# A change to a kernel

A Trainium2 kernel in Tile for eight cores. Each change is traced through the code before it is run; then its result is given, and at the end why.

## The inputs

From the reference program:

~~~python
D_MODEL = 1024
BATCH = 1
SEQ = 2048
DEPTH = 1
POOL_WIDTH = D_MODEL
POOL_GROUPS = 4
POOL_GROUP_WIDTH = POOL_WIDTH // POOL_GROUPS
POOL_WINDOWS = (2, 4, 8, 16)
GLA_HEADS = 4
GLA_KEY_WIDTH = D_MODEL // 2
GLA_VALUE_WIDTH = D_MODEL
GLA_HEAD_K = GLA_KEY_WIDTH // GLA_HEADS
GLA_HEAD_V = GLA_VALUE_WIDTH // GLA_HEADS
GLA_GATE_RANK = 16
GLA_GATE_NORMALIZER = 16.0
GLA_CHUNK = 64
N_BRANCHES = 2
RMS_EPS = 1e-6
IN_SPLITS = (POOL_WIDTH, POOL_WIDTH, GLA_KEY_WIDTH, GLA_KEY_WIDTH, GLA_VALUE_WIDTH, GLA_VALUE_WIDTH, GLA_GATE_RANK, GLA_GATE_RANK, D_MODEL, D_MODEL)
IN_WIDTH = sum(IN_SPLITS)
kernel_name = "hybrid_pool_gla_gated_block"
_drawn_inputs = setup_float32
def setup_float32(seed: int = 0) -> dict:
    key = jax.random.key(0)
    ks = jax.random.split(key, 20)
    def nrm(k, shape, scale):
        return jax.random.normal(k, shape, jnp.float32) * scale
    L = DEPTH
    return {
        "x": nrm(ks[0], (BATCH, SEQ, D_MODEL), 1.0),
        "c": nrm(ks[1], (BATCH, D_MODEL), 1.0),
        "w_ada": nrm(ks[2], (L, D_MODEL, 3 * D_MODEL), 0.5 * D_MODEL ** -0.5),
        "b_ada": nrm(ks[3], (L, 3 * D_MODEL), 0.02),
        "g_pre": 1.0 + nrm(ks[4], (L, D_MODEL), 0.02),
        "g_post": 1.0 + nrm(ks[5], (L, D_MODEL), 0.02),
        "w_in": nrm(ks[6], (L, D_MODEL, IN_WIDTH), D_MODEL ** -0.5),
        "pool_w": nrm(ks[7], (L, POOL_GROUPS, POOL_GROUP_WIDTH, POOL_GROUP_WIDTH), POOL_GROUP_WIDTH ** -0.5),
        "pool_scale": 1.0 + nrm(ks[8], (L, POOL_WIDTH), 0.02),
        "gk_up_fwd": nrm(ks[9], (L, GLA_GATE_RANK, GLA_KEY_WIDTH), GLA_GATE_RANK ** -0.5),
        "gk_bias_fwd": nrm(ks[10], (L, GLA_KEY_WIDTH), 0.02),
        "gk_up_bwd": nrm(ks[11], (L, GLA_GATE_RANK, GLA_KEY_WIDTH), GLA_GATE_RANK ** -0.5),
        "gk_bias_bwd": nrm(ks[12], (L, GLA_KEY_WIDTH), 0.02),
        "gla_norm_g": 1.0 + nrm(ks[13], (L, GLA_HEAD_V), 0.02),
        "w_proj_pool": nrm(ks[14], (L, POOL_WIDTH, D_MODEL), POOL_WIDTH ** -0.5),
        "w_proj_gla": nrm(ks[15], (L, GLA_VALUE_WIDTH, D_MODEL), GLA_VALUE_WIDTH ** -0.5),
        "w_out": nrm(ks[16], (L, D_MODEL, D_MODEL), D_MODEL ** -0.5),
    }
def setup_float32(seed=0):
    import zlib
    import numpy as np
    out = dict(_drawn_inputs(seed))
    spreads = {}
    factors = {'g_pre': 5.643,
     'g_post': 22.443,
     'pool_scale': 26.478,
     'gk_bias_fwd': 64.0,
     'gk_bias_bwd': 64.0,
     'gla_norm_g': 64.0}
    for name, (base, spread) in spreads.items():
        noise = np.random.default_rng([zlib.crc32(name.encode()), seed]).standard_normal(out[name].shape)
        drawn = base * np.exp(spread * noise) if base else spread * noise
        out[name] = jnp.asarray(drawn.astype(out[name].dtype))
    for name, factor in factors.items():
        out[name] = (out[name] * factor).astype(out[name].dtype)
    return out
def setup_inputs():
    return {k: jnp.asarray(v).astype(jnp.bfloat16) for k, v in setup_float32(0).items()}
~~~

## The kernel

This version passes the check below.

~~~python
import numpy as np
import concourse.bass as bass
from concourse import mybir
from concourse.libnrt import ArmIdentity
from concourse.kernels.custom_comms.operand import get_peer_info
F32 = mybir.dt.float32
BF = mybir.dt.bfloat16
U8 = mybir.dt.uint8
ALU = mybir.AluOpType
AF = mybir.ActivationFunctionType
ET = mybir.EngineType
GROUPS = [list(range(8))]
D = 1024
KT = 8
T = 256
WINDOWS = (2, 4, 8, 16)
O_PIN, O_PG, O_Q, O_K, O_V, O_GG, O_LF, O_LB, O_BP, O_BG = 0, 1024, 2048, 2560, 3072, 4096, 5120, 5136, 5152, 6176
PIECES = ((0, 0, 128), (1, 0, 64), (1, 64, 64))
GROUPED = ((1, 2, 4), (3, 5), (6, 7))
SEM_OF = tuple({q: 3 * i + j for j, qs in enumerate(GROUPED) for q in qs} for i in range(3))
LO, HI = slice(0, 512), slice(512, 1024)
HT_ORDER = (0, 1, 6, 4, 2, 3, 7, 5)
SYNC = mybir.DependencyInfo(mybir.DependencyClass.Sync, mybir.DependencyReason.DATA)
def input_shard_spec():
    eight = ("core_a", "core_b", "hbm")
    return {"x": (None, eight, None), "w_ada": (None, None, eight), "b_ada": (None, eight)}
def _edge_tables():
    tab = np.zeros((8, 4 * 16 + 16), dtype=np.float32)
    for r in range(8):
        for g, w in enumerate(WINDOWS):
            for e in range(16):
                pos = r * T + (e if e < 8 else T - 16 + e)
                cnt = min(pos + w // 2, 8 * T) - max(pos - w // 2, 0)
                tab[r, g * 16 + e] = w / cnt
        if r > 0:
            tab[r, 64 + r - 1] = 1.0
        if r < 7:
            tab[r, 72 + r + 1] = 1.0
    return tab
def kernel(tc, ins, outs):
    nc = tc.nc
    PE, ACT, DVE, POOL, SP = nc.tensor, nc.scalar, nc.vector, nc.gpsimd, nc.sync
    out = outs[0][0] if len(outs[0].shape) == 3 else outs[0][:, :]
    x = ins["x"][0]
    w_in = ins["w_in"][0].rearrange("(k p) n -> p k n", p=128)
    edge_dram = nc.inline_tensor(_edge_tables(), name="edge_tab")
    from contextlib import ExitStack
    es = ExitStack()
    with es:
        const = es.enter_context(tc.sbuf_pool(name="const", bufs=1))
        wpool = es.enter_context(tc.sbuf_pool(name="wpool", bufs=9))
        work = es.enter_context(tc.sbuf_pool(name="work", bufs=1))
        tmp = es.enter_context(tc.sbuf_pool(name="tmp", bufs=2))
        psum = es.enter_context(tc.psum_pool(name="psum", bufs=1))
        es.enter_context(tc.manual_schedule())
        def mm_ps(shape, dt=F32, name="mm"):
            return psum.tile(shape, dt, tag="mm", bufs=6, name=name)
        def aux_ps(shape, dt=F32, name="aux"):
            return psum.tile(shape, dt, tag="aux", bufs=2, name=name)
        ACT.preload_act_table_set("natural_log_exp_and_others")
        xt = const.tile([128, 2, D], BF, name="xt")
        SP.dma_start(out=xt[:, 0, :], in_=x[0:128, :])
        stage_c = const.tile([8, 128], BF, name="stage_c")
        SP.dma_start(out=stage_c[:], in_=ins["c"][0].rearrange("(r f) -> r f", f=128))
        SP.dma_start(out=xt[:, 1, :], in_=x[128:256, :])
        wada = work.tile([128, KT, 384], BF, tag="wada", name="wada")
        wada_src = ins["w_ada"][0].rearrange("(k p) n -> p k n", p=128)
        bada = const.tile([3, 128], BF, name="bada")
        for ks in (slice(0, 2), slice(2, 5), slice(5, 8)):
            SP.dma_start(out=wada[:, ks, :], in_=wada_src[:, ks, :])
            if ks.start == 0:
                SP.dma_start(out=bada[:], in_=ins["b_ada"][0].rearrange("(c p) -> c p", c=3))
        stage = const.tile([18, 128], BF, name="stage")
        SP.dma_start(out=stage[0:8, :], in_=ins["g_pre"][0].rearrange("(r f) -> r f", f=128))
        ones = const.tile([128, 128], BF, name="ones")
        DVE.memset(ones[:], 1.0)
        warm = const.tile([128, 512], BF, name="warm")
        DVE.memset(warm[:], 0.5)
        ident = const.tile([128, 128], BF, name="ident")
        POOL.affine_select(ident[:], ones[:], pattern=[[-1, 128]], compare_op=ALU.is_equal, fill=0.0, base=0, channel_multiplier=1)
        epsc = const.tile([128, 1], F32, name="epsc")
        DVE.memset(epsc[:], 1e-6)
        ss = const.tile([128, 5], F32, name="ss")
        rstd = const.tile([128, 3], F32, name="rstd")
        pair = const.tile([128, 128], F32, name="pair")
        pair_b = const.tile([128, 128], BF, name="pair_b")
        mean_w = const.tile([128, 128], BF, name="mean_w")
        DVE.memset(mean_w[:], 1.0 / 256.0)
        wlr = const.tile([128, KT, 32], BF, name="wlr")
        lr = const.tile([128, 2, 128], BF, name="lr")
        DVE.memset(lr[:], 1.0)
        lrT = const.tile([128, T], BF, name="lrT")
        gup = const.tile([128, 256], BF, name="gup")
        SP.dma_start(out=wlr[:], in_=w_in[:, :, O_LF:O_LF + 32])
        def load(key, c0):
            t = wpool.tile([128, KT, 256], BF, tag="w", name=f"{key}{c0}")
            return t, SP.dma_start(out=t[:], in_=ins[key][0].rearrange("(k p) n -> p k n", p=128)[:, :, c0:c0 + 256])
        def loads(key, c0, n):
            return [load(key, c0 + 256 * i)[0] for i in range(n)]
        wk = loads("w_in", O_K, 1)
        def gate_weights(d, what, n, row):
            for i in range(2):
                r0 = 64 * i + 32 * d + row
                SP.dma_start(out=gup[r0:r0 + n, :], in_=what[:, 256 * i:256 * i + 256])
        def gate_bias(d):
            gate_weights(d, ins[("gk_bias_fwd", "gk_bias_bwd")[d]], 1, 16)
        gate_weights(0, ins["gk_up_fwd"][0], 16, 0)
        gate_weights(1, ins["gk_up_bwd"][0], 16, 0)
        gate_bias(0)
        wps = mm_ps([128, 512], name="wps")
        def spin(n, cols=512):
            for _ in range(n):
                PE.matmul(wps[:, 0:cols], lhsT=ones[:], rhs=warm[:, 0:cols], start=True, stop=True)
        xT = [mm_ps([128, 4, 128], name=f"xT{j}") for j in range(4)]
        xn = work.tile([128, KT, T], BF, tag="asT", name="xn")
        diag = const.tile([128, 2, 128], BF, name="diag")
        junk = work.tile([128, 512], BF, name="junk")
        junk2 = work.tile([128, D], BF, tag="y1", name="junk2")
        bias = const.tile([128, 2], F32, name="bias")
        def x_squares(m):
            ACT.activation(junk[:, 0:512], xt[:, m, 0:512], AF.Square, accum_out=ss[:, 2 * m:2 * m + 1])
            DVE.scalar_tensor_tensor(junk2[:, 0:512], xt[:, m, 512:1024], 1.0, xt[:, m, 512:1024], op0=ALU.mult, op1=ALU.mult, accum_out=ss[:, 2 * m + 1:2 * m + 2])
            DVE.tensor_scalar(bias[:, m:m + 1], ss[:, 2 * m + 1:2 * m + 2], 1.0 / D, 1e-6, op0=ALU.mult, op1=ALU.add)
        def x_stats(m):
            ACT.activation(rstd[:, m:m + 1], ss[:, 2 * m:2 * m + 1], AF.Ln, scale=1.0 / D, bias=bias[:, m:m + 1])
            ACT.activation(rstd[:, m:m + 1], rstd[:, m:m + 1], AF.Exp, scale=-0.5)
        def x_transpose(m):
            for k in range(KT):
                PE.matmul(xT[2 * m + k // 4][:, k % 4, :], lhsT=xt[:, m, k * 128:(k + 1) * 128], rhs=diag[:, m, :], start=True, stop=True)
        def x_evac(m, engs):
            for half, eng in enumerate(engs):
                dst, src = xn[:, 4 * half:4 * half + 4, m * 128:(m + 1) * 128], xT[2 * m + half][:]
                if eng is ACT:
                    ACT.copy(dst, src)
                else:
                    DVE.tensor_copy(dst, src)
        ada = const.tile([128, 8, 3], F32, name="ada")
        adac = ada[:].rearrange("p r c -> p (r c)")
        seg = work.tile([128, 16, 65], F32, tag="p1", name="seg")
        g16 = [work.tile([128, 2, 16, 65], F32, tag=f"g16{d}", name=f"g16{d}") for d in range(2)]
        la = [g[:, 0] for g in g16]
        cum = [g[:, 1] for g in g16]
        tri_f = tmp.tile([128, 4, 128], BF, tag="tm1", bufs=5, name="tri_f")
        tri = const.tile([128, 4, 128], U8, name="tri")
        with tc.collective(replica_groups=GROUPS, shared_outs=[ada[:]], sems=1) as cc:
            POOL.memset(seg[:], 1.0)
            POOL.memset(seg[:, :, 0:1], 0.0)
            POOL.memset(la[0][:, :, 64:65], 0.0)
            POOL.memset(la[1][:, :, 0:1], 0.0)
            POOL.memset(tri_f[:], 1.0)
            POOL.affine_select(tri_f[:], tri_f[:], pattern=[[0, 4], [1, 128]], compare_op=ALU.is_ge, fill=0.0, base=0, channel_multiplier=-1)
            POOL.tensor_copy(tri[:], tri_f[:])
            for c in range(2):
                POOL.tensor_add(pair_b[:, 64 * c:64 * c + 64], ident[:, 0:64], ident[:, 64:128])
                POOL.tensor_copy(pair[:, 64 * c:64 * c + 64], ident[:, 0:64])
                POOL.tensor_add(pair[:, 64 * c:64 * c + 64], pair[:, 64 * c:64 * c + 64], ident[:, 64:128])
            spin(4)
            cps = aux_ps([128, 8], BF, name="cps")
            PE.transpose(cps[:], stage_c[:], ident[0:8, 0:8])
            spin(4)
            x_squares(0)
            ce = const.tile([128, 8], F32, name="ce")
            ACT.activation(ce[:], cps[:], AF.Exp, scale=-1.0)
            x_stats(0)
            DVE.tensor_scalar_add(ce[:], ce[:], 1.0)
            DVE.reciprocal(ce[:], ce[:])
            x_squares(1)
            x_stats(1)
            sc = const.tile([128, 8], BF, name="sc")
            DVE.tensor_mul(sc[:], ce[:], cps[:])
            adaps = mm_ps([128, 3], name="adaps")
            def ada_columns(ks):
                for c in range(3):
                    cs = slice(c * 128, (c + 1) * 128)
                    for k in ks:
                        PE.matmul(adaps[:, c:c + 1], lhsT=wada[:, k, cs], rhs=sc[:, k:k + 1], start=False, stop=(k == KT - 1 and c == 2))
            for m in range(2):
                DVE.tensor_scalar_mul(diag[:, m, :], ident[:], rstd[:, m:m + 1])
            x_transpose(0)
            PE.matmul(adaps[:], lhsT=bada[:], rhs=ident[0:3, 0:3], start=True, stop=False)
            ada_columns((0, 1))
            ada_columns((2, 3, 4))
            ada_columns((5, 6, 7))
            x_transpose(1)
            stps = aux_ps([128, 8], BF, name="stps")
            PE.transpose(stps[:], stage[0:8, :], ident[0:8, 0:8])
            ada_mine = const.tile([128, 3], F32, name="ada_mine")
            ada_ready = DVE.tensor_copy(ada_mine[:], adaps[:])
            (recv,) = cc.sems
            inc = cc.remote_dma_broadcast_einops(ada[:], ada_mine[:], remote_sem=recv, repeat="R p f -> S p R f")
            cc.wait_inc(recv, inc, acquire=[ada[:]])
        x_evac(0, (ACT, ACT))
        x_evac(1, (DVE, ACT))
        cols = const.tile([128, 18], F32, name="cols")
        DVE.tensor_copy(cols[:, 0:8], stps[:])
        spin(3)
        shift = adac[:, 0:8]
        gs = const.tile([128, 8], F32, name="gs")
        DVE.scalar_tensor_tensor(gs[:], adac[:, 8:16], 1.0, cols[:, 0:8], op0=ALU.add, op1=ALU.mult)
        hT = [const.tile([128, T], BF, name=f"hT{k}") for k in range(KT)]
        spin(2)
        for k in HT_ORDER:
            if k in (6, 7):
                ACT.activation(hT[k][:], xn[:, k, :], AF.Identity, bias=shift[:, k:k + 1], scale=gs[:, k:k + 1])
            else:
                eng = POOL if k in (4, 5) else DVE
                eng.tensor_scalar(hT[k][:], xn[:, k, :], gs[:, k:k + 1], shift[:, k:k + 1], op0=ALU.mult, op1=ALU.add)
        def own(k):
            return hT[k][:]
        def proj_pair(w, name):
            ps = mm_ps([128, 2, T], name=name)
            for i in range(2):
                for k in range(KT):
                    PE.matmul(ps[:, i, :], lhsT=w[:, k, i * 128:(i + 1) * 128], rhs=own(k), start=(k == 0), stop=(k == KT - 1))
            return ps
        t, dma = load("w_in", O_K + 256)
        tc.add_manual_dep(dma.ins, ada_ready.ins.name, SYNC, reason="the ada exchange goes first")
        wk.append(t)
        gate_bias(1)
        wpin = loads("w_in", O_PIN, 4)
        wv = loads("w_in", O_V, 4)
        edge = const.tile([128, 80], F32, name="edge")
        SP.dma_start(out=edge[:], in_=edge_dram[bass.ds(SP.partition_id(), 1), :].to_broadcast([128, 80]))
        SP.dma_start(out=stage[8:16, :], in_=ins["pool_scale"][0].rearrange("(r f) -> r f", f=128))
        SP.dma_start(out=stage[16:18, :], in_=ins["gla_norm_g"][0].rearrange("(r f) -> r f", f=128))
        wq = loads("w_in", O_Q, 2)
        ada_dram = nc.dram_tensor("gate_row", [1, D], F32)
        SP.dma_start(out=ada_dram[0].rearrange("(j p) -> p j", p=128), in_=adac[:, 16:24])
        gpost = const.tile([128, D], BF, name="gpost")
        SP.dma_start(out=gpost[:], in_=ins["g_post"][:, :].to_broadcast([128, D]))
        gg = const.tile([128, D], F32, name="gg")
        SP.dma_start(out=gg[:], in_=ada_dram[:, :].to_broadcast([128, D]))
        lrps = [aux_ps([128, 32], name=f"lrps{m}") for m in range(2)]
        kps0 = [mm_ps([128, T], name=f"kps0{i}") for i in range(2)]
        for k in HT_ORDER:
            first, last = k == HT_ORDER[0], k == HT_ORDER[-1]
            for m in range(2):
                PE.matmul(lrps[m][:], lhsT=hT[k][:, m * 128:(m + 1) * 128], rhs=wlr[:, k, :], start=first, stop=last)
            PE.matmul(kps0[0][:], lhsT=wk[0][:, k, 0:128], rhs=own(k), start=first, stop=last)
        for m in range(2):
            ACT.copy(lr[:, m, :].rearrange("p (i d c) -> p i d c", i=2, d=2)[:, :, :, 0:16],
                     lrps[m][:].rearrange("p (d c) -> p d c", d=2).unsqueeze(1).to_broadcast([128, 2, 2, 16]))
        kT = work.tile([128, 4, T], BF, tag="ke", bufs=1, name="kT")
        qT = work.tile([128, 4, T], BF, name="qT")
        def gate_logits():
            z = [[mm_ps([128, 2, T], name=f"z{d}{i}") for i in range(2)] for d in range(2)]
            for j in range(2):
                for d in range(2):
                    for i in range(2):
                        rows = slice(64 * i + 32 * d, 64 * i + 32 * d + 17)
                        PE.matmul(z[d][i][:, j, :], lhsT=gup[rows, j * 128:(j + 1) * 128], rhs=lrT[rows, :], start=True, stop=True)
            return [[t[:].rearrange("p a b -> p (a b)") for t in zd] for zd in z]
        az1 = work.tile([128, 2, 512], F32, tag="p12", name="az1")
        def log_decay(d, zs):
            azs = [tmp.tile([128, 512], F32, tag="az", name="az") if d == 0 else az1[:, i] for i in range(2)]
            for az, z in zip(azs, zs):
                ACT.activation(az[:], z, AF.Abs)
            for az in azs:
                ACT.activation(az[:], az[:], AF.Exp, scale=-1.0)
            for az in azs:
                ACT.activation(az[:], az[:], AF.Ln, bias=1.0)
            for i, (az, z) in enumerate(zip(azs, zs)):
                z3, az3 = z.rearrange("p (c t) -> p c t", t=64), az[:].rearrange("p (c t) -> p c t", t=64)
                DVE.scalar_tensor_tensor(la[d][:, 8 * i:8 * i + 8, d:d + 64], z3, 0.0, az3, op0=ALU.min, op1=ALU.subtract)
        Dc = const.tile([128, 2, 4, 4], F32, name="Dc")
        fA = const.tile([128, 2, 4, 2], F32, name="fA")
        fB = const.tile([128, 2, 4, 2], F32, name="fB")
        D12 = const.tile([128, 2, 4], F32, name="D12")
        tot = const.tile([128, 2, 4], F32, name="tot")
        ebig = [l[:, :, 0:64] for l in la]
        esml = [c[:, :, 0:64] for c in cum]
        def scan(d):
            DVE.tensor_tensor_scan(cum[d].rearrange("p a b -> p (a b)"), seg[:].rearrange("p a b -> p (a b)"),
                                   la[d].rearrange("p a b -> p (a b)"), 0.0, op0=ALU.mult, op1=ALU.add)
        def recentre(d):
            halves = cum[d].rearrange("p (g e) t -> p g e t", e=2)
            POOL.tensor_tensor(halves[:, :, 0, 0:64], halves[:, :, 0, 0:64], halves[:, :, 0, 64:65].to_broadcast([128, 8, 64]), op=ALU.subtract)
        def exps(d):
            ACT.activation(Dc[:, d].rearrange("p h c -> p (h c)"), cum[d][:, :, 64], AF.Exp, scale=1.0 / 16)
            ACT.activation(ebig[d], cum[d][:, :, 0:64], AF.Exp, scale=-1.0 / 16)
            ACT.activation(esml[d], cum[d][:, :, 0:64], AF.Exp, scale=1.0 / 16)
        def factors(d, eng):
            eng.tensor_mul(D12[:, d], Dc[:, d, :, 1], Dc[:, d, :, 2])
            eng.tensor_copy(fA[:, d, :, 1], Dc[:, d, :, 3])
            eng.tensor_mul(fA[:, d, :, 0], D12[:, d], Dc[:, d, :, 3])
            eng.tensor_copy(fB[:, d, :, 0], Dc[:, d, :, 0])
            eng.tensor_mul(fB[:, d, :, 1], D12[:, d], Dc[:, d, :, 0])
            eng.tensor_mul(tot[:, d], fB[:, d, :, 1], Dc[:, d, :, 3])
        def big(name):
            return work.tile([128, 4, T], BF, name=name)
        def c16(t):
            return t[:].rearrange("p h (c t) -> p (h c) t", c=4)
        def g8(t):
            return t[:].rearrange("p h (m t) -> p (h m) t", m=2)
        def core_scale(eng, dst, src, f):
            eng.tensor_tensor(g8(dst), g8(src), f.rearrange("p h m -> p (h m)").unsqueeze(2).to_broadcast([128, 8, 128]), op=ALU.mult)
        A = [big(f"A{d}") for d in range(2)]
        B = [big(f"B{d}") for d in range(2)]
        A256 = [big(f"A256{d}") for d in range(2)]
        B256 = [big(f"B256{d}") for d in range(2)]
        Ae = [work.tile([128, 4, 128], BF, name=f"Ae{d}") for d in range(2)]
        Bs = [work.tile([128, 4, 128], BF, name=f"Bs{d}") for d in range(2)]
        def project_k(ps, w, i):
            for k in range(KT):
                PE.matmul(ps, lhsT=w[:, k, i * 128:(i + 1) * 128], rhs=own(k), start=(k == 0), stop=(k == KT - 1))
        project_k(kps0[1][:], wk[0], 1)
        for i in range(2):
            DVE.tensor_copy(kT[:, i, :], kps0[i][:])
        lrtp = aux_ps([128, T], BF, name="lrtp")
        for m in range(2):
            PE.transpose(lrtp[:, m * 128:(m + 1) * 128], lr[:, m, :], ident[:])
        ACT.copy(lrT[:], lrtp[:])
        kps1 = mm_ps([128, 2, T], name="kps1")
        project_k(kps1[:, 0, :], wk[1], 0)
        zs = gate_logits()
        project_k(kps1[:, 1, :], wk[1], 1)
        DVE.tensor_copy(kT[:, 2:4, :], kps1[:])
        log_decay(0, zs[0])
        scan(0)
        recentre(0)
        log_decay(1, zs[1])
        scan(1)
        rec = const.tile([128, 8, 260], BF, name="rec")
        S = const.tile([128, 8, 256], BF, name="S")
        near = work.tile([128, 8, 2, 64], F32, name="near")
        states = es.enter_context(ExitStack())
        cc = states.enter_context(tc.collective(replica_groups=GROUPS, shared_outs=[near[:], rec[:], S[:]], sems=3))
        U = work.tile([128, 8, T + 16], F32, name="U")
        for g in range(4):
            ps = proj_pair(wpin[g], f"pin{g}")
            ACT.copy(U[:, 2 * g:2 * g + 2, 8:8 + T], ps[:])
            if g == 2:
                exps(0)
        recentre(1)
        ends = const.tile([128, 2, 64], F32, name="ends")
        for e, lo in ((0, 8), (1, T)):
            POOL.tensor_copy(ends[:, e].rearrange("p (c t) -> p c t", t=8), U[:, :, lo:lo + 8])
        inc = cc.remote_dma_broadcast_einops(near[:].rearrange("p r e n -> p r (e n)"), ends[:].rearrange("p e n -> p (e n)"), remote_sem=cc.sems[2], repeat="R p f -> S p R f")
        cc.wait_inc(cc.sems[2], inc, acquire=[near[:]])
        exps(1)
        def halo(eng, tag, side, lo):
            pick = tmp.tile([128, 8, 64], F32, tag=tag, bufs=1, name="pick")
            eng.tensor_tensor(pick[:], near[:, :, 1 - side, :], edge[:, 64 + 8 * side:72 + 8 * side].unsqueeze(2).to_broadcast([128, 8, 64]), op=ALU.mult)
            eng.tensor_add(pick[:, 0:4], pick[:, 0:4], pick[:, 4:8])
            eng.tensor_add(pick[:, 0:2], pick[:, 0:2], pick[:, 2:4])
            p8 = pick[:].rearrange("p r (c t) -> p r c t", t=8)
            eng.tensor_add(U[:, :, lo:lo + 8], p8[:, 0], p8[:, 1])
        halo(POOL, "wsp", 0, 0)
        factors(0, DVE)
        DVE.tensor_mul(c16(A[0]), c16(kT), ebig[0])
        core_scale(DVE, A256[0], A[0], fA[:, 0])
        factors(1, DVE)
        DVE.tensor_mul(c16(B[1]), c16(kT), esml[1])
        core_scale(DVE, B256[1], B[1], fB[:, 1])
        v = [const.tile([128, D], BF, name=f"v{m}") for m in range(2)]
        vps = {}
        def project_v(i, m, cs=(0, 1)):
            if 0 in cs:
                vps[i, m] = mm_ps([128, 512], name=f"vps{m}{i}")
            ps = vps[i, m]
            for c in cs:
                for k in range(KT):
                    PE.matmul(ps[:, c * 256:(c + 1) * 256], lhsT=hT[k][:, m * 128:(m + 1) * 128], rhs=wv[2 * i + c][:, k, :], start=(k == 0), stop=(k == KT - 1))
            if 1 in cs:
                ACT.copy(v[m][:, i * 512:(i + 1) * 512], ps[:])
        project_v(0, 0)
        project_v(0, 1)
        project_v(1, 0)
        stps = aux_ps([128, 18], BF, name="stps2")
        PE.transpose(stps[:], stage[:], ident[0:18, 0:18])
        DVE.tensor_copy(cols[:, 8:18], stps[:, 8:18])
        pay = const.tile([128, 8, 260], BF, name="pay")
        dec = pay[:, :, 256:260].rearrange("p (h x) e -> p h x e", x=2)
        st = const.tile([128, 8, 256], BF, name="st")
        POOL.memset(st[:, 0, 0:128], 0.0)
        POOL.memset(st[:, 7, 128:256], 0.0)
        def project_q(i):
            ps = proj_pair(wq[i], f"qps{i}")
            ACT.mul(qT[:, 2 * i:2 * i + 2, :], ps[:], 128.0 ** -0.5)
        def end_state(d):
            src = A256[0] if d == 0 else B256[1]
            tps = aux_ps([128, 8, 128], BF, name=f"ktps{d}")
            for h in range(4):
                for m in range(2):
                    PE.transpose(tps[:, h * 2 + m, :], src[:, h, m * 128:(m + 1) * 128], ident[:])
            ke = work.tile([128, 8, 128], BF, tag=("ke", "y0")[d], bufs=1, name=f"ke{d}")
            ACT.copy(ke[:], tps[:])
            return ke
        def end_kv(d, ke):
            for hp in range(2):
                ps = mm_ps([128, 2, 2, 128], name=f"kv{d}{hp}")
                for j in range(2):
                    h = hp * 2 + j
                    for m in range(2):
                        PE.matmul(ps[:, j].rearrange("p a b -> p (a b)"), lhsT=ke[:, h * 2 + m, :], rhs=v[m][:, h * 256:(h + 1) * 256], start=(m == 0), stop=(m == 1))
                DVE.tensor_copy(pay[:, hp * 4:hp * 4 + 4, d * 128:(d + 1) * 128], ps[:].rearrange("p a b c -> p (a b) c"))
        pooled = [const.tile([128, 2, T], BF, name=f"pooled{g}") for g in range(4)]
        def pool_group(g, eng):
            w, u = WINDOWS[g], U[:, 2 * g:2 * g + 2]
            n, step = T + 16, 1
            s = tmp.tile([128, 2, T + 16], F32, tag="wsp" if eng is POOL else "ws", bufs=1, name="ws")
            while step < w:
                n -= step
                src = u if step == 1 else s
                eng.tensor_add(s[:, :, 0:n], src[:, :, 0:n], src[:, :, step:step + n])
                step *= 2
            o = 8 - w // 2
            for e0, t0_ in ((0, 0), (8, T - 8)):
                eng.tensor_tensor(s[:, :, o + t0_:o + t0_ + 8], s[:, :, o + t0_:o + t0_ + 8],
                                  edge[:, g * 16 + e0:g * 16 + e0 + 8].unsqueeze(1).to_broadcast([128, 2, 8]), op=ALU.mult)
            def finish():
                DVE.scalar_tensor_tensor(pooled[g][:], s[:, :, o:o + T], 1.0 / w, u[:, :, 8:8 + T], op0=ALU.mult, op1=ALU.subtract)
            return finish
        for d in range(2):
            for xh_ in range(2):
                DVE.tensor_copy(dec[:, :, xh_, 2 * d], tot[:, d])
                DVE.tensor_sub(dec[:, :, xh_, 2 * d + 1], tot[:, d], dec[:, :, xh_, 2 * d])
        halo(DVE, "ws", 1, T + 8)
        ke0 = end_state(0)
        project_v(1, 1, (0,))
        ke1 = end_state(1)
        project_v(1, 1, (1,))
        pool_group(0, DVE)()
        end_kv(0, ke0)
        end_kv(1, ke1)
        inc = cc.remote_dma_broadcast_einops(rec[:], pay[:], remote_sem=cc.sems[0], rearrange="R P S F -> S P R F")
        cc.wait_inc(cc.sems[0], inc, acquire=[rec[:]])
        finish3 = pool_group(3, POOL)
        pool_group(1, DVE)()
        project_q(0)
        project_q(1)
        DVE.tensor_mul(c16(B[0]), c16(qT), esml[0])
        DVE.tensor_mul(c16(A[1]), c16(qT), ebig[1])
        pool_group(2, DVE)()
        finish3()
        wpg = loads("w_in", O_PG, 4)
        poolw = work.tile([128, 8, 256], BF, name="poolw")
        SP.dma_start(out=poolw[:], in_=ins["pool_w"][0].rearrange("g (k p) d -> p (g k) d", p=128))
        asT = work.tile([128, KT, T], BF, tag="asT", name="asT")
        def gated_pool(j):
            ps = proj_pair(wpg[j], f"pg{j}")
            spg = tmp.tile([128, 2, T], BF, tag="tm1", bufs=5, name="spg")
            ACT.activation(spg[:], ps[:], AF.Silu)
            return spg
        def gated_pool_out(j, spg):
            aps = mm_ps([128, 2, T], name=f"a{j}")
            for i in range(2):
                for k in range(2):
                    PE.matmul(aps[:, i, :], lhsT=poolw[:, j * 2 + k, i * 128:(i + 1) * 128], rhs=pooled[j][:, k, :], start=(k == 0), stop=(k == 1))
            for i in range(2):
                ct = j * 2 + i
                DVE.scalar_tensor_tensor(asT[:, ct, :], aps[:, i, :], cols[:, 8 + ct:9 + ct], spg[:, i, :], op0=ALU.mult, op1=ALU.mult)
        ACT.preload_act_table_set("silu_and_others")
        spg0 = gated_pool(0)
        spg1 = gated_pool(1)
        rdec = const.tile([128, 8, 2], F32, name="rdec")
        for d in range(2):
            DVE.tensor_add(rdec[:, :, d], rec[:, :, 256 + 2 * d], rec[:, :, 257 + 2 * d])
        curs = [None, None]
        for step in range(7):
            for d in range(2):
                a_, b_ = (step, step + 1) if d == 0 else (7 - step, 6 - step)
                nxt = work.tile([128, 128], F32, tag=f"S{d}", bufs=2, name=f"S{d}")
                kv = rec[:, a_, d * 128:(d + 1) * 128]
                if curs[d] is None:
                    DVE.tensor_copy(nxt[:], kv)
                else:
                    DVE.scalar_tensor_tensor(nxt[:], curs[d][:], rdec[:, a_, d:d + 1], kv, op0=ALU.mult, op1=ALU.add)
                POOL.tensor_copy(st[:, b_, d * 128:(d + 1) * 128], nxt[:])
                curs[d] = nxt
        inc = cc.remote_dma_broadcast_einops(S[:], st[:], remote_sem=cc.sems[1], rearrange="R P S F -> S P R F")
        cc.wait_inc(cc.sems[1], inc, acquire=[S[:]])
        core_scale(POOL, A256[1], A[1], fA[:, 1])
        core_scale(POOL, B256[0], B[0], fB[:, 0])
        def half_scale(eng, dst, src, lo, f):
            eng.tensor_tensor(dst[:], src[:, :, lo:lo + 128], f.unsqueeze(2).to_broadcast([128, 4, 128]), op=ALU.mult)
        for d in range(2):
            half_scale(POOL, Ae[d], A[d], 0, Dc[:, d, :, 1])
            half_scale(POOL, Bs[d], B[d], 128, Dc[:, d, :, 2])
        POOL.tensor_scalar_mul(gpost[:], gpost[:], 0.5)
        POOL.tensor_mul(gg[:], gg[:], gpost[:])
        gated_pool_out(0, spg0)
        spg2 = gated_pool(2)
        gated_pool_out(1, spg1)
        spg3 = gated_pool(3)
        wgg = loads("w_in", O_GG, 4)
        wbp = loads("w_in", O_BP, 4)
        wbg = loads("w_in", O_BG, 4)
        wpp = loads("w_proj_pool", 0, 4)
        wpgl = loads("w_proj_gla", 0, 4)
        wo = loads("w_out", 0, 4)
        sg = const.tile([128, KT, T], BF, name="sg")
        tbp = work.tile([128, KT, T], BF, tag="wada", name="tbp")
        late = work.tile([128, 3, KT, T], BF, tag="p12", name="late")
        og, mg, tbg = late[:, 0], late[:, 1], late[:, 2]
        for j in range(4):
            ps = proj_pair(wgg[j], f"gg{j}")
            ACT.activation(sg[:, 2 * j:2 * j + 2, :], ps[:], AF.Silu)
            if j in (1, 2):
                gated_pool_out(1 + j, (spg2, spg3)[j - 1])
        for j in range(4):
            ps = proj_pair(wbp[j], f"bp{j}")
            ACT.activation(tbp[:, 2 * j:2 * j + 2, :], ps[:], AF.Tanh, scale=0.5)
        scT = [work.tile([128, 4, T], BF, tag=f"scT{m}", name=f"scT{m}") for m in range(2)]
        t0, t1 = slice(0, 128), slice(128, 256)
        for m, ts in enumerate((t0, t1)):
            fps = mm_ps([128, 4, 128], name=f"f{m}")
            bps = mm_ps([128, 4, 128], name=f"b{m}")
            for h in range(4):
                PE.matmul(bps[:, h, :], lhsT=B[1][:, h, ts], rhs=A[1][:, h, ts], start=True, stop=True)
            for h in range(4):
                PE.matmul(fps[:, h, :], lhsT=A[0][:, h, ts], rhs=B[0][:, h, ts], start=True, stop=True)
            ACT.copy(scT[m][:, :, ts], bps[:])
            DVE.copy_predicated(scT[m][:, :, ts], tri[:], fps[:])
        for m, ts, lh, rh in ((0, t1, Ae[0], Bs[0]), (1, t0, Bs[1], Ae[1])):
            ops_ = mm_ps([128, 4, 128], name=f"off{m}")
            for h in range(4):
                PE.matmul(ops_[:, h, :], lhsT=lh[:, h, :], rhs=rh[:, h, :], start=True, stop=True)
            ACT.copy(scT[m][:, :, ts], ops_[:])
        for j in range(4):
            ps = proj_pair(wbg[j], f"bg{j}")
            ACT.activation(tbg[:, 2 * j:2 * j + 2, :], ps[:], AF.Tanh, scale=0.5)
        x2 = work.tile([128, 2, 512], BF, tag="A0", name="x2")
        gg2 = work.tile([128, 512], F32, tag="A1", name="gg2")
        for g, cs in enumerate((LO, HI)):
            rows = slice(64 * g, 64 * g + 64)
            POOL.tensor_copy(gg2[rows, :], gg[rows, cs])
            for i in range(2):
                POOL.tensor_copy(x2[rows, i, :], xt[64 * i:64 * i + 64, 1, cs])
        states.close()
        ev = [work.tile([128, 7, D], BF, tag=f"g16{m}", name=f"ev{m}") for m in range(2)]
        cc = es.enter_context(tc.collective(replica_groups=GROUPS, shared_outs=[e[:] for e in ev], sems=9))
        ACT.preload_act_table_set("natural_log_exp_and_others")
        ops_h, sqs = [None] * 4, [None] * 4
        def o_head(h):
            ps = mm_ps([128, 2, T], name=f"o{h}")
            for i in range(2):
                r = 2 * h + i
                for m in range(2):
                    PE.matmul(ps[:, i, :], lhsT=v[m][:, r * 128:(r + 1) * 128], rhs=scT[m][:, h, :], start=(m == 0), stop=False)
                PE.matmul(ps[:, i, :], lhsT=S[:, r, 0:128], rhs=B256[0][:, h, :], start=False, stop=False)
                PE.matmul(ps[:, i, :], lhsT=S[:, r, 128:256], rhs=A256[1][:, h, :], start=False, stop=True)
            sq = tmp.tile([128, 2, T], BF, tag="tm1", bufs=5, name="sq")
            ACT.activation(sq[:], ps[:], AF.Square)
            DVE.tensor_add(sq[:, 0, :], sq[:, 0, :], sq[:, 1, :])
            ops_h[h], sqs[h] = ps, sq
        def o_norm(h):
            ms = aux_ps([128, T], name=f"ms{h}")
            PE.matmul(ms[:], lhsT=mean_w[:], rhs=sqs[h][:, 0, :], start=True, stop=True)
            rs = tmp.tile([128, T], F32, tag="rs", name="rs")
            ACT.activation(rs[:], ms[:], AF.Ln, bias=epsc[:])
            ACT.activation(rs[:], rs[:], AF.Exp, scale=-0.5)
            t = tmp.tile([128, 2, T], BF, tag="tm1", bufs=5, name="og_t")
            for i in range(2):
                DVE.scalar_tensor_tensor(t[:, i, :], ops_h[h][:, i, :], cols[:, 16 + i:17 + i], rs[:], op0=ALU.mult, op1=ALU.mult)
            DVE.tensor_mul(og[:, 2 * h:2 * h + 2, :], t[:], sg[:, 2 * h:2 * h + 2, :])
        yp = work.tile([128, KT, T], BF, tag="p1", name="yp")
        def y_pool(j):
            yps = mm_ps([128, 2, T], name=f"ypp{j}")
            for i in range(2):
                for k in range(KT):
                    PE.matmul(yps[:, i, :], lhsT=wpp[j][:, k, i * 128:(i + 1) * 128], rhs=asT[:, k, :], start=(k == 0), stop=(k == KT - 1))
            DVE.scalar_tensor_tensor(yp[:, 2 * j:2 * j + 2, :], tbp[:, 2 * j:2 * j + 2, :], 1.0, yps[:], op0=ALU.add, op1=ALU.mult)
        o_head(0)
        o_head(1)
        o_head(2)
        o_norm(0)
        o_head(3)
        o_norm(1)
        y_pool(0)
        o_norm(2)
        y_pool(1)
        o_norm(3)
        y_pool(2)
        y_pool(3)
        def y_gla(m, p0, n, half):
            ts, cs = slice(m * 128 + p0, m * 128 + p0 + n), slice(4 * half, 4 * half + 4)
            yps = mm_ps([128, 4, n], name=f"ygp{m}{p0}{half}")
            for i in range(4):
                w = wpgl[2 * half + i // 2]
                for k in range(KT):
                    PE.matmul(yps[:, i, :], lhsT=w[:, k, (i % 2) * 128:(i % 2 + 1) * 128], rhs=og[:, k, ts], start=(k == 0), stop=(k == KT - 1))
            def merge():
                t = tmp.tile([128, 4, n], BF, tag="tm1", bufs=5, name="yg_t")
                DVE.scalar_tensor_tensor(t[:], tbg[:, cs, ts], 1.0, yps[:], op0=ALU.add, op1=ALU.mult)
                DVE.tensor_add(mg[:, cs, ts], t[:], yp[:, cs, ts])
            return merge
        y = [work.tile([128, D], BF, tag="y0", name="y0"), work.tile([128, 2, 512], BF, tag="y1", name="y1")]
        def out_tile(m):
            ssq = tmp.tile([128, 4], F32, tag="ssq", name="ssq")
            yt = work.tile([128, D], BF, tag="wada", name="yt")
            pss = [mm_ps([128, 256], name=f"out{m}{c}") for c in range(4)]
            for ks in ((0, 1, 2, 3), (4, 5, 6, 7)):
                for c in range(4):
                    for k in ks:
                        PE.matmul(pss[c][:], lhsT=mg[:, k, m * 128:(m + 1) * 128], rhs=wo[c][:, k, :], start=(k == 0), stop=(k == KT - 1))
            r = tmp.tile([128, 1], F32, tag="r", name="r")
            rb = tmp.tile([128, 1], F32, tag="rb", name="rb")
            last = aux_ps([128, 2], name=f"last{m}")
            for c in range(4):
                ACT.activation(junk[:, 0:256], pss[c][:], AF.Square, scale=0.5, accum_out=ssq[:, c:c + 1] if c < 3 else last[:, 0:1])
                if c == 3:
                    ACT.activation(last[:, 1:2], last[:, 0:1], AF.Ln, scale=1.0 / D, bias=rb[:])
                    ACT.activation(r[:], last[:, 1:2], AF.Exp, scale=-0.5)
                if c == 2:
                    DVE.tensor_reduce(rb[:], ssq[:, 0:3], axis=mybir.AxisListType.X, op=ALU.add)
                    DVE.tensor_scalar(rb[:], rb[:], 1.0 / D, 1e-6, op0=ALU.mult, op1=ALU.add)
                DVE.tensor_mul(yt[:, c * 256:(c + 1) * 256], pss[c][:], gg[:, c * 256:(c + 1) * 256])
            def finish():
                ACT.mul(yt[:, HI], yt[:, HI], r[:])
                DVE.scalar_tensor_tensor(y[0][:, LO], yt[:, LO], r[:], xt[:, 0, LO], op0=ALU.mult, op1=ALU.add)
                DVE.tensor_add(y[0][:, HI], yt[:, HI], xt[:, 0, HI])
            return finish
        def out_half(p0, before=lambda: None, last=False):
            ts = slice(128 + p0, 192 + p0)
            chunks = (slice(0, 256), slice(256, 384), slice(384, 512)) if last else (slice(0, 256), slice(256, 512))
            pss = [mm_ps([128, cs.stop - cs.start], name=f"out{p0}{c}") for c, cs in enumerate(chunks)]
            for ks in ((0, 1, 2, 3), (4, 5, 6, 7)):
                for c, cs in enumerate(chunks):
                    ws = slice(cs.start % 256, cs.start % 256 + cs.stop - cs.start)
                    for k in ks:
                        for g in range(2):
                            PE.matmul(pss[c][64 * g:64 * g + 64, :], lhsT=mg[:, k, ts], rhs=wo[2 * g + cs.start // 256][:, k, ws], start=(k == 0), stop=(k == KT - 1))
            before()
            sq2 = tmp.tile([128, 3], F32, tag="ssq", name="sq2")
            for c, cs in enumerate(chunks):
                ACT.activation(junk[:, 0:cs.stop - cs.start], pss[c][:], AF.Square, scale=0.5, accum_out=sq2[:, c:c + 1])
                DVE.tensor_mul(yts[:, p0 // 64, cs], pss[c][:], gg2[:, cs])
            parts = [(pair, sq2[:, c:c + 1]) for c in range(len(chunks))]
            if not last:
                hi = tmp.tile([128, 2], BF, tag="sqh", name="sqh")
                lo = tmp.tile([128, 2], BF, tag="sql", name="sql")
                DVE.tensor_copy(hi[:], sq2[:, 0:2])
                DVE.tensor_sub(lo[:], sq2[:, 0:2], hi[:])
                parts = [(pair_b, t[:, c:c + 1]) for c in range(2) for t in (hi, lo)]
            r = tmp.tile([128, 1], F32, tag="r", name="r")
            def row_sums():
                total = aux_ps([128, 1], name=f"sum{p0}")
                for i, (w, sq) in enumerate(parts):
                    for rows in (slice(0, 64), slice(64, 128)) if last else (slice(0, 128),):
                        PE.matmul(total[rows, :], lhsT=w[:, rows], rhs=sq, start=(i == 0), stop=(i == len(parts) - 1))
                ACT.activation(r[:], total[:], AF.Ln, scale=1.0 / D, bias=epsc[:])
                ACT.activation(r[:], r[:], AF.Exp, scale=-0.5)
            def finish():
                DVE.scalar_tensor_tensor(y[1][:, p0 // 64, :], yts[:, p0 // 64, :], r[:], x2[:, p0 // 64, :], op0=ALU.mult, op1=ALU.add)
            return row_sums, finish
        y_gla(0, 0, 128, 0)()
        y_gla(0, 0, 128, 1)()
        finish = out_tile(0)
        yts = work.tile([128, 2, 512], BF, tag="wada", name="yts")
        merge_b0 = y_gla(1, 0, 64, 0)
        finish()
        merge_b0()
        y_gla(1, 0, 64, 1)()
        merge_c0 = y_gla(1, 64, 64, 0)
        row_sums, finish = out_half(0, merge_c0)
        y_gla(1, 64, 64, 1)()
        row_sums()
        finish()
        row_sums, finish = out_half(64, last=True)
        row_sums()
        finish()
        by_logical = {}
        for kk in range(128):
            a = ArmIdentity(kk, n=128)
            by_logical[a.logical] = a
        outv = out.rearrange("(r m p) d -> m p r d", r=8, m=2)
        for arm in tc.SwitchCoreId(engines=[ET.Pool, ET.SP], n=128):
            rank = arm.logical % 8
            first = arm.logical - rank
            if rank == 0:
                cc.wait_entry_barrier(synchronizes=[])
                def engines_of(q):
                    return get_peer_info(by_logical[first + q].pa, arm.pa).peer_dma_mask.bit_count()
                for i, (m, p0, n) in enumerate(PIECES):
                    ps_ = slice(p0, p0 + n)
                    if m == 0:
                        SP.dma_start(out=outv[0, :, 0, :], in_=y[0][:])
                    else:
                        for g, cs in enumerate((LO, HI)):
                            SP.dma_start(out=outv[1, ps_, 0, cs], in_=y[1][64 * g:64 * g + 64, p0 // 64, :])
                    for qs in GROUPED:
                        n_sends = 1 if m == 0 else 2
                        cc.wait_inc(cc.sems[SEM_OF[i][qs[0]]], n_sends * sum(engines_of(q) for q in qs), acquire=[ev[m][ps_, q - 1, :] for q in qs])
                        for run in ((1,), (2, 4)) if len(qs) == 3 else (qs,):
                            d = run[-1] - run[0] or 1
                            rows, slots = slice(run[0], run[-1] + 1, d), slice(run[0] - 1, run[-1], d)
                            SP.dma_start(out=outv[m, ps_, rows, :], in_=ev[m][ps_, slots, :])
            else:
                to = get_peer_info(arm.pa, by_logical[first].pa)
                for i, (m, p0, n) in enumerate(PIECES):
                    ps_ = slice(p0, p0 + n)
                    parts = [(slice(0, D), y[0][:])] if m == 0 else [(cs, y[1][64 * g:64 * g + 64, p0 // 64, :]) for g, cs in enumerate((LO, HI))]
                    for cs, src in parts:
                        cc.remote_dma(ev[m][ps_, rank - 1, cs], src, remote_sem=cc.sems[SEM_OF[i][rank]], pid=to.peer_pid,
                                      routing_id=to.peer_routing_id, dma_engine_mask=to.peer_dma_mask)
~~~

## The check

Each version is built for the chip and then run in the instruction-level simulator with its race detector on. The run must end, and the outputs must be finite and agree with the reference within bounds. A version can fail by a data race, a semaphore race, a deadlock, NaN or inf, wrong values, a read of memory that it has not written, or a refusal by the build. The simulator fills memory that was never written with NaN and refuses most reads of bytes that still belong to an earlier tile. Tile gives a tile its slot at its first write; tiles of one tag take their slots in the order in which the code first writes them, while other ready work may be reordered; a deadlock over slots is found when the kernel is built.

## Change 1, to the kernel above

~~~diff
--- before.py
+++ after.py
@@ -16,8 +16,8 @@
 WINDOWS = (2, 4, 8, 16)
 O_PIN, O_PG, O_Q, O_K, O_V, O_GG, O_LF, O_LB, O_BP, O_BG = 0, 1024, 2048, 2560, 3072, 4096, 5120, 5136, 5152, 6176
 PIECES = ((0, 0, 128), (1, 0, 64), (1, 64, 64))
-GROUPED = ((1, 2, 4), (3, 5), (6, 7))
-SEM_OF = tuple({q: 3 * i + j for j, qs in enumerate(GROUPED) for q in qs} for i in range(3))
+GROUPED = (((1, 2, 4), (3, 5), (6, 7)), ((2, 4), (1, 3, 5), (6, 7)), ((2, 4), (1, 3, 5), (6, 7)))
+SEM_OF = tuple({q: 3 * i + j for j, qs in enumerate(g) for q in qs} for i, g in enumerate(GROUPED))
 LO, HI = slice(0, 512), slice(512, 1024)
 HT_ORDER = (0, 1, 6, 4, 2, 3, 7, 5)
 SYNC = mybir.DependencyInfo(mybir.DependencyClass.Sync, mybir.DependencyReason.DATA)
@@ -92,9 +92,9 @@
         lrT = const.tile([128, T], BF, name="lrT")
         gup = const.tile([128, 256], BF, name="gup")
         SP.dma_start(out=wlr[:], in_=w_in[:, :, O_LF:O_LF + 32])
-        def load(key, c0):
-            t = wpool.tile([128, KT, 256], BF, tag="w", name=f"{key}{c0}")
-            return t, SP.dma_start(out=t[:], in_=ins[key][0].rearrange("(k p) n -> p k n", p=128)[:, :, c0:c0 + 256])
+        def load(key, c0, t=None):
+            t = wpool.tile([128, KT, 256], BF, tag="w", name=f"{key}{c0}") if t is None else t
+            return t, SP.dma_start(out=t[:] , in_=ins[key][0].rearrange("(k p) n -> p k n", p=128)[:, :, c0:c0 + 256])
         def loads(key, c0, n):
             return [load(key, c0 + 256 * i)[0] for i in range(n)]
         wk = loads("w_in", O_K, 1)
@@ -488,7 +488,10 @@
         wbg = loads("w_in", O_BG, 4)
         wpp = loads("w_proj_pool", 0, 4)
         wpgl = loads("w_proj_gla", 0, 4)
-        wo = loads("w_out", 0, 4)
+        wo = loads("w_out", 0, 1)
+        spare = work.tile([128, 2, KT, 256], BF, tag="U", name="spare")
+        for i, t in enumerate((work.tile([128, KT, 256], BF, tag="near", name="spare1"), spare[:, 0], spare[:, 1])):
+            wo.append(load("w_out", 256 * (i + 1), t)[0])
         sg = const.tile([128, KT, T], BF, name="sg")
         tbp = work.tile([128, KT, T], BF, tag="wada", name="tbp")
         late = work.tile([128, 3, KT, T], BF, tag="p12", name="late")
@@ -555,24 +558,25 @@
                 DVE.scalar_tensor_tensor(t[:, i, :], ops_h[h][:, i, :], cols[:, 16 + i:17 + i], rs[:], op0=ALU.mult, op1=ALU.mult)
             DVE.tensor_mul(og[:, 2 * h:2 * h + 2, :], t[:], sg[:, 2 * h:2 * h + 2, :])
         yp = work.tile([128, KT, T], BF, tag="p1", name="yp")
-        def y_pool(j):
-            yps = mm_ps([128, 2, T], name=f"ypp{j}")
+        def y_pool(j, t0_, n):
+            ts = slice(t0_, t0_ + n)
+            yps = mm_ps([128, 2, n], name=f"ypp{t0_}{j}")
             for i in range(2):
                 for k in range(KT):
-                    PE.matmul(yps[:, i, :], lhsT=wpp[j][:, k, i * 128:(i + 1) * 128], rhs=asT[:, k, :], start=(k == 0), stop=(k == KT - 1))
-            DVE.scalar_tensor_tensor(yp[:, 2 * j:2 * j + 2, :], tbp[:, 2 * j:2 * j + 2, :], 1.0, yps[:], op0=ALU.add, op1=ALU.mult)
+                    PE.matmul(yps[:, i, :], lhsT=wpp[j][:, k, i * 128:(i + 1) * 128], rhs=asT[:, k, ts], start=(k == 0), stop=(k == KT - 1))
+            DVE.scalar_tensor_tensor(yp[:, 2 * j:2 * j + 2, ts], tbp[:, 2 * j:2 * j + 2, ts], 1.0, yps[:], op0=ALU.add, op1=ALU.mult)
         o_head(0)
         o_head(1)
         o_head(2)
         o_norm(0)
         o_head(3)
         o_norm(1)
-        y_pool(0)
+        y_pool(0, 0, 128)
         o_norm(2)
-        y_pool(1)
+        y_pool(1, 0, 128)
         o_norm(3)
-        y_pool(2)
-        y_pool(3)
+        y_pool(2, 0, 128)
+        y_pool(3, 0, 128)
         def y_gla(m, p0, n, half):
             ts, cs = slice(m * 128 + p0, m * 128 + p0 + n), slice(4 * half, 4 * half + 4)
             yps = mm_ps([128, 4, n], name=f"ygp{m}{p0}{half}")
@@ -588,7 +592,7 @@
         y = [work.tile([128, D], BF, tag="y0", name="y0"), work.tile([128, 2, 512], BF, tag="y1", name="y1")]
         def out_tile(m):
             ssq = tmp.tile([128, 4], F32, tag="ssq", name="ssq")
-            yt = work.tile([128, D], BF, tag="wada", name="yt")
+            yt = work.tile([128, D], BF, tag="B0", name="yt")
             pss = [mm_ps([128, 256], name=f"out{m}{c}") for c in range(4)]
             for ks in ((0, 1, 2, 3), (4, 5, 6, 7)):
                 for c in range(4):
@@ -647,16 +651,21 @@
         y_gla(0, 0, 128, 0)()
         y_gla(0, 0, 128, 1)()
         finish = out_tile(0)
-        yts = work.tile([128, 2, 512], BF, tag="wada", name="yts")
-        merge_b0 = y_gla(1, 0, 64, 0)
+        yts = work.tile([128, 2, 512], BF, tag="B1", name="yts")
         finish()
-        merge_b0()
+        for j in range(4):
+            y_pool(j, 128, 64)
+        y_gla(1, 0, 64, 0)()
         y_gla(1, 0, 64, 1)()
-        merge_c0 = y_gla(1, 64, 64, 0)
-        row_sums, finish = out_half(0, merge_c0)
-        y_gla(1, 64, 64, 1)()
+        for j in range(2):
+            y_pool(j, 192, 64)
+        row_sums, finish = out_half(0)
+        for j in range(2, 4):
+            y_pool(j, 192, 64)
         row_sums()
         finish()
+        y_gla(1, 64, 64, 0)()
+        y_gla(1, 64, 64, 1)()
         row_sums, finish = out_half(64, last=True)
         row_sums()
         finish()
@@ -678,12 +687,12 @@
                         SP.dma_start(out=outv[0, :, 0, :], in_=y[0][:])
                     else:
                         for g, cs in enumerate((LO, HI)):
-                            SP.dma_start(out=outv[1, ps_, 0, cs], in_=y[1][64 * g:64 * g + 64, p0 // 64, :])
-                    for qs in GROUPED:
+                            POOL.dma_start(out=outv[1, ps_, 0, cs], in_=y[1][64 * g:64 * g + 64, p0 // 64, :])
+                    for qs in GROUPED[i]:
                         n_sends = 1 if m == 0 else 2
                         cc.wait_inc(cc.sems[SEM_OF[i][qs[0]]], n_sends * sum(engines_of(q) for q in qs), acquire=[ev[m][ps_, q - 1, :] for q in qs])
-                        for run in ((1,), (2, 4)) if len(qs) == 3 else (qs,):
-                            d = run[-1] - run[0] or 1
+                        for run in ((1,), (2, 4)) if qs == (1, 2, 4) else (qs,):
+                            d = run[1] - run[0] if len(run) > 1 else 1
                             rows, slots = slice(run[0], run[-1] + 1, d), slice(run[0] - 1, run[-1], d)
                             SP.dma_start(out=outv[m, ps_, rows, :], in_=ev[m][ps_, slots, :])
             else:
~~~

### Trace

1. Hunks in order.
 - `GROUPED` becomes one grouping per piece, and `SEM_OF` is rebuilt from it (nine cc semaphores).
 - `load` takes an optional target `t`.
 - `wo` keeps one wpool tile. `wo[1]` is a work tile with tag "near"; `wo[2]` and `wo[3]` are halves of `spare`, tag "U".
 - `y_pool(j, t0_, n)` covers a token range, and its PSUM tile becomes `[128, 2, n]`, tag "mm".
 - `yt` moves from tag "wada" to "B0", and `yts` from "wada" to "B1".
 - The tail is reordered: three rounds of `y_pool`, with merges called at once.
 - Rank 0's own y[1] stores go to `POOL.dma_start`. The receive loop uses `GROUPED[i]` and a new `d`.

2. Semaphore indices. For i=0, ranks 1,2,4 map to 0, ranks 3,5 to 1 and ranks 6,7 to 2. For i=1, ranks 2,4 map to 3, ranks 1,3,5 to 4 and ranks 6,7 to 5. For i=2 the indices are 6, 7, 8. `sems=9` holds them all. The sender uses `cc.sems[SEM_OF[i][rank]]`, and the receiver uses `SEM_OF[i][qs[0]]` with a sum over the same `qs`. For i=1, group (1,3,5), each rank sends two parts and `n_sends` is 2. Each semaphore has one wait, for its complete total, so no subset of increments can meet it. This closes.

3. Receive slices. For (1,3,5), `qs == (1, 2, 4)` is false, so run=(1,3,5) and d=3-1=2. Rows are slice(1,6,2) = 1,3,5, and slots are slice(0,5,2) = 0,2,4. The old formula would have given d=4; the new one does not. For (2,4), d=2: rows 2,4 and slots 1,3. For (6,7), d=1: rows 6,7 and slots 5,6. For (3,5) in piece 0, d=2. Run (1,) has d=1. Every rank from 1 to 7 appears once per piece, and each slot lies in the matching `acquire` list. Closed.

4. Weight targets by size. `U` is 8·272·4 = 8704 bytes per partition, and `spare` is 2·8·256·2 = 8192. `near` is 8·2·64·4 = 4096, and `spare1` is 8·256·2 = 4096. Neither enlarges its tag. `spare[:, 0]` is an access pattern, and `t[:]` on such a view is the form already used for `az1[:, i]` followed by `az[:]`. `wo[2][:, k, ws]` indexes it in the shape [128, KT, 256].

5. Could the loads overwrite live data? The last readers of `U` are the `pool_group` adds and `finish` calls, ending with `finish3()`, and all precede the load in code. The last readers of `near` are `halo(POOL, "wsp", 0, 0)` and `halo(DVE, "ws", 1, T + 8)`. Tile orders a new tile's first write after the old tile's accesses. Remote writes to `near` end at `cc.wait_inc(cc.sems[2], inc, acquire=[near[:]])`, before the halo reads, and no later send targets `near`.

6. `near` is in `shared_outs` of the collective that `states.close()` ends, and the `spare1` load stands before that close. Could the slot be held until then, making a cycle? Whether the close touches `near` is not printed. Even if it did, only SP would wait at the `spare1` load. No printed SP instruction between that load and the close has to run first. The first consumers of `wo[1]` on PE come in `out_tile`, after the close. The printed lines show no cycle.

7. Slots of "w", bufs=9. `wpp` now lives until `y_pool(3, 192, 64)`, which is after `out_tile(0)` and `out_half(0)` have consumed `wo`. Would `wo` need a slot that `wpp` holds? The last tiles of the tag are wpp 4, wpgl 4 and wo 1, which is nine. `wo[0]` therefore needs the slot of `wbg[3]`, the tile nine before it, and that is freed by the bg projections. No later "w" tile exists. With the former four wo tiles it would have locked; with one it does not.

8. "wada", "B0" and "B1". `tbp` (wada) is now read through the last `y_pool`, and `yt`/`yts` no longer follow it there, so that wait is gone. B0 and B1 are [128, 4, 256] BF = 2048 bytes; `yt` is 1024·2 = 2048 and `yts` is 2·512·2 = 2048. B[0] is last read by the fps matmuls, `core_scale(POOL, B256[0], ...)` and `half_scale` into Bs[0]. B[1] is last read by the bps matmuls and `half_scale` into Bs[1]. All of these precede the tail and depend on nothing in it. `asT` has no successor in its tag.

9. Does every merge read written parts of `yp`? m=0 reads tokens 0:128, filled by four calls with (0,128). m=1, p0=0 reads 128:192, filled by the j=0..3 loop. m=1, p0=64 reads 192:256, filled by j=0,1 before `out_half(0)` and j=2,3 after it, both before `y_gla(1, 64, 64, 0)`. `out_half(0)` reads `mg` at 128:192, merged in both halves just before. `out_half(64)` reads 192:256, also merged. `og` is complete after `o_norm(3)`. Closed.

10. PSUM. mm 6 plus aux 2 is eight banks. In `y_pool` the i=1 group's `start` clears bits of the whole bank, but group i=0 has already finished. The Trainium skill's PSUM page says the clear touches bits and leaves data, so this is safe. For n=64 the tile is 512 bytes, one bank at most.

11. Bank rotation in the tail runs ygp×2, out×4, ypp×4, ygp×2, ypp×2, out×2, ypp×2, ygp×2, out×3. Each has a bank once the tile six earlier and all before it are evacuated. First ypp: needs the first ygp merged, and that merge is ahead on DVE. ypp 192, j=0: needs the third of the ypp 128 tiles, evacuated earlier on DVE. First tile of `out_half(64)`: needs the first `out_half(0)` tile, which is read by ACT and DVE before `row_sums`. `finish()` of out_tile now stands before the ypp evacuations on DVE; it waits on `r` from ACT, which needs the out banks and `rb`, and DVE computes `rb` ahead of `finish()`. No wait turns back.

12. Small tmp tags. "r" has bufs=2: `out_half(64)` reuses the slot of `out_tile`, whose `finish` is done. "ssq" behaves likewise. The aux order is last0, sum0, sum64, with readers ahead.

13. `POOL.dma_start` from y[1]: SBUF to DRAM, same dtype, legal on the Pool queue, and Pool is in `engines=[ET.Pool, ET.SP]`. It follows `finish`, which writes `y[1][:, p0 // 64, :]`. Its destinations have r=0 and disjoint `cs`, while for m=1 SP writes r≥1. If the cc waits sit on Pool behind it, it still needs only rank 0's own DVE, and no peer waits for rank 0's store. No cycle.

14. No fault was found. The riskiest access is the `spare1` load into the slot of the remotely written `near`; it is closed by `cc.wait_inc(cc.sems[2], inc, acquire=[near[:]])` and the halo reads that follow. Next is the nine-slot count, which closes exactly. The forecast is that the version passes; the remaining doubt is how the collective's close treats `near`.

Verdict before the run: it passes the check (chance of passing: 86 in 100).

### Result

The version passed the check.

## Why change 1 passed

A near version deadlocked:

~~~text
concourse.bass_interp.DeadlockException: Deadlock detected!
Tile w_out256_960 (needed by I-961, InstDMACopy from kernel.py::97) is waiting for a slot of tag 'w' of pool 'wpool' (bufs=9); all of that tag's slots are held by w_out0_958, w_proj_gla0_950, w_proj_gla256_952, w_proj_gla512_954, w_proj_gla768_956, w_proj_pool0_942, w_proj_pool256_944, w_proj_pool512_946, w_proj_pool768_948.
If the tiles on a line above must be live at the same time, raise bufs= for their tag or give some of them another tag.
Core 0, ins I-963, InstDMACopy from kernel.py::97 deadlocked waiting for instruction I-961, InstDMACopy from kernel.py::97 to start in instruction I-963
[cut]
~~~

From that version to this one:

~~~diff
--- before.py
+++ after.py
@@ -93,7 +93,7 @@
         gup = const.tile([128, 256], BF, name="gup")
         SP.dma_start(out=wlr[:], in_=w_in[:, :, O_LF:O_LF + 32])
-        def load(key, c0):
-            t = wpool.tile([128, KT, 256], BF, tag="w", name=f"{key}{c0}")
-            return t, SP.dma_start(out=t[:], in_=ins[key][0].rearrange("(k p) n -> p k n", p=128)[:, :, c0:c0 + 256])
+        def load(key, c0, t=None):
+            t = wpool.tile([128, KT, 256], BF, tag="w", name=f"{key}{c0}") if t is None else t
+            return t, SP.dma_start(out=t[:] , in_=ins[key][0].rearrange("(k p) n -> p k n", p=128)[:, :, c0:c0 + 256])
         def loads(key, c0, n):
             return [load(key, c0 + 256 * i)[0] for i in range(n)]
@@ -489,5 +489,8 @@
         wpp = loads("w_proj_pool", 0, 4)
         wpgl = loads("w_proj_gla", 0, 4)
-        wo = loads("w_out", 0, 4)
+        wo = loads("w_out", 0, 1)
+        spare = work.tile([128, 2, KT, 256], BF, tag="U", name="spare")
+        for i, t in enumerate((work.tile([128, KT, 256], BF, tag="near", name="spare1"), spare[:, 0], spare[:, 1])):
+            wo.append(load("w_out", 256 * (i + 1), t)[0])
         sg = const.tile([128, KT, T], BF, name="sg")
         tbp = work.tile([128, KT, T], BF, tag="wada", name="tbp")
~~~

The place most likely to break was the count of live tiles under tag "w" with `bufs=9`. The change calls `y_pool` in three rounds, the last being `y_pool(j, 192, 64)`, with j=0,1 before `out_half(0)` and j=2,3 after it. So all four `wpp` tiles are still held when `out_tile(0)` consumes `wo`. `wpgl` is held later still, by the last `y_gla`. That makes wpp 4 + wpgl 4 + wo 4 = 12 tiles for nine slots.

The near version kept `wo = loads("w_out", 0, 4)`. Its message shows exactly this: `w_out256` waits for a slot while `w_out0`, the four `w_proj_gla` tiles and the four `w_proj_pool` tiles hold all nine. `out_tile(0)` needs `w_out256` on PE before the later `y_pool` calls that would free `wpp`.

The passing version keeps one `wo` tile in "w" (4 + 4 + 1 = 9) and puts the other three in "near" (4096 bytes) and "U" (8192 of 8704 bytes), whose earlier users finish in the pooling phase. The rule comes from the message: tiles live together must fit their tag's `bufs`. In the kernel before the change, `y_pool(0)` to `y_pool(3)` all preceded `out_tile(0)`, so `wpp` was released before the later `wo` tiles were needed.

On a chip. No chip run of this version is shown, and a pass in the simulator leaves that open.

The trace in hindsight. Step 7 decided it: nine tiles, nine slots, and "With the former four wo tiles it would have locked", which the near version's message confirms. Steps 4 and 5 hold: 8192 bytes in 8704, 4096 in 4096, and the halo and pooling reads come first.

Step 11 has one false detail: the tile six before the first `ypp` tile of the 192 round is the first of the four `ypp` tiles of the 128 round, not the third. That tile too is evacuated earlier on DVE, so the step's conclusion stands. Step 6 left open how the collective's close treats `near`; the run settles that the checker accepts the reuse. Step 13's "If the cc waits sit on Pool behind it" is conditional; `cc.wait_inc` by default executes nothing and holds no engine, so that doubt does not arise.

To carry over. When a reorder lengthens the life of weight tiles in a shared tag, count every tile of that tag that must be live at once against `bufs`, and move the excess to tags whose earlier users have finished.
